# A change to a kernel

A Trainium2 kernel in raw Bass. Each change is traced through the code before it is run; then its result is given, and at the end why.

## The inputs

From the reference program:

~~~python
D_MODEL = 1024
BATCH = 1
SEQ = 256
DEPTH = 2
HEAD_DIM = 64
FOX_HEADS = 4
NSA_HEADS = 6
NSA_KV_HEADS = 2
DSA_HEADS = 6
MIX_WIDTH = (FOX_HEADS + NSA_HEADS + DSA_HEADS) * HEAD_DIM
ROPE_THETA = 10000.0
Q_BLOCK = 128
NSA_Q_BLOCK = 64
CMP_LEN = 32
CMP_STRIDE = 16
CMP_HIDDEN = 2 * HEAD_DIM
SEL_BLOCK = 64
SEL_TOPN = 16
WINDOW = 512
IDX_HEADS = 4
IDX_DIM = 64
DSA_TOPK = 256
N_EXPERTS = 64
N_GROUPS = 8
TOPK_GROUPS = 4
MOE_TOPK = 8
EXPERT_DIM = 256
SHARED_DIM = 256
ROUTED_SCALE = 2.5
MOE_BLOCK = 256
ALPHA = (2 * DEPTH) ** 0.25
BETA = (8 * DEPTH) ** -0.25
LN_EPS = 1e-5
NEG = -1e30
FORCE = 1e6
N_IN = sum(width for _, width in SEGMENTS)
kernel_name = 'hybrid_fox_nsa_dsa_moe_deepnorm'
_drawn_inputs = setup_inputs
def setup_inputs(seed: int = 0) -> dict:
    key = jax.random.key(seed)
    ks = jax.random.split(key, 24)
    def nrm(k, shape, scale):
        return jax.random.normal(k, shape, jnp.float32) * scale
    L = DEPTH
    return {
        'x': nrm(ks[0], (BATCH, SEQ, D_MODEL), 1.0),
        'w_in': nrm(ks[1], (L, D_MODEL, N_IN), D_MODEL ** -0.5),
        'fox_forget_bias': 3.0 + nrm(ks[2], (L, FOX_HEADS), 0.5),
        'cmp_pos_k': nrm(ks[3], (L, CMP_LEN, HEAD_DIM), 0.1),
        'cmp_w1_k': nrm(ks[4], (L, CMP_LEN * HEAD_DIM, CMP_HIDDEN), (CMP_LEN * HEAD_DIM) ** -0.5),
        'cmp_w2_k': nrm(ks[5], (L, CMP_HIDDEN, HEAD_DIM), CMP_HIDDEN ** -0.5),
        'cmp_pos_v': nrm(ks[6], (L, CMP_LEN, HEAD_DIM), 0.1),
        'cmp_w1_v': nrm(ks[7], (L, CMP_LEN * HEAD_DIM, CMP_HIDDEN), (CMP_LEN * HEAD_DIM) ** -0.5),
        'cmp_w2_v': nrm(ks[8], (L, CMP_HIDDEN, HEAD_DIM), CMP_HIDDEN ** -0.5),
        'w_out': nrm(ks[9], (L, MIX_WIDTH, D_MODEL), MIX_WIDTH ** -0.5 * BETA),
        'ln1_g': 1.0 + nrm(ks[10], (L, D_MODEL), 0.01),
        'ln1_b': nrm(ks[11], (L, D_MODEL), 0.01),
        'w_router': nrm(ks[12], (L, D_MODEL, N_EXPERTS), D_MODEL ** -0.5),
        'b_router': nrm(ks[13], (L, N_EXPERTS), 0.01),
        'w_gate': nrm(ks[14], (L, N_EXPERTS, D_MODEL, EXPERT_DIM), D_MODEL ** -0.5),
        'w_up': nrm(ks[15], (L, N_EXPERTS, D_MODEL, EXPERT_DIM), D_MODEL ** -0.5),
        'w_down': nrm(ks[16], (L, N_EXPERTS, EXPERT_DIM, D_MODEL), EXPERT_DIM ** -0.5 * BETA),
        'ws_gate': nrm(ks[17], (L, D_MODEL, SHARED_DIM), D_MODEL ** -0.5),
        'ws_up': nrm(ks[18], (L, D_MODEL, SHARED_DIM), D_MODEL ** -0.5),
        'ws_down': nrm(ks[19], (L, SHARED_DIM, D_MODEL), SHARED_DIM ** -0.5 * BETA),
        'ln2_g': 1.0 + nrm(ks[20], (L, D_MODEL), 0.01),
        'ln2_b': nrm(ks[21], (L, D_MODEL), 0.01),
    }
def setup_inputs(seed=0):
    import zlib
    import numpy as np
    out = dict(_drawn_inputs(seed))
    spreads = {}
    factors = {'cmp_pos_k': 4.265}
    for name, (base, spread) in spreads.items():
        noise = np.random.default_rng([zlib.crc32(name.encode()), seed]).standard_normal(out[name].shape)
        drawn = base * np.exp(spread * noise) if base else spread * noise
        out[name] = jnp.asarray(drawn.astype(out[name].dtype))
    for name, factor in factors.items():
        out[name] = (out[name] * factor).astype(out[name].dtype)
    return out
~~~

## The kernel

This version passes the check below. Parts that the changes do not touch are left out, as marked.

~~~python
import numpy as np
import concourse.bass as bass
from concourse import mybir
from contextlib import ExitStack
F32 = mybir.dt.float32
F32R = mybir.dt.float32r
BF16 = mybir.dt.bfloat16
I32 = mybir.dt.int32
ALU = mybir.AluOpType
ACT = mybir.ActivationFunctionType
AX = mybir.AxisListType.X
P = 128
DEPTH, D, T = 2, 1024, 256
TT = T // P
KD = D // P
HD = 64
# ... lines 17 to 19 left out
PIECE = 256
N_IN_PIECES, N_OUT_PIECES = 11, 4
CROWS = 32
FROWS = 32
RING = 5
STREAM = [("in", c) for c in range(7)] + [("cmp", 0), ("cmp", 1)] + [("in", c) for c in range(7, 11)] + [("out", n) for n in range(4)]
SPLIT_IN = [n for n, (what, c) in enumerate(STREAM) if what == "in" and c >= 2]
SPLIT_OUT = [n for n, (what, c) in enumerate(STREAM) if what == "out"]
SPLIT = SPLIT_IN + SPLIT_OUT
HI_RING = 4
LAST_IN_SLOT = STREAM.index(("in", 10)) % RING
assert LAST_IN_SLOT not in [n % RING for n in SPLIT_OUT]
LO_VECTOR = (2, 3, 6, 14, 15, 16)
LO_POOL = [n for n in SPLIT if n not in LO_VECTOR]
CMP_LEN, CMP_STRIDE = 32, 16
NC = (T - CMP_LEN) // CMP_STRIDE + 1
CPAIRS = CMP_LEN // 2
TOPK = min(256, T // 4)
NE, EF = 64, 256
# ... lines 39 to 41 left out
PAIRS = NE // 2
# ... lines 43 to 49 left out
EW = KD * 2 * EF + (EF // P) * D
EGU = KD * 2 * EF
QUARTERS, HALVES = 4, 2
CHUNKS = QUARTERS + HALVES
# ... lines 54 to 79 left out
class Order:
    def __init__(self, eng, sem):
        self.eng, self.sem, self.n = eng, sem, 0
    def mark(self, ins):
        self.n += 1
        ins.then_inc(self.sem, 1)
    def link(self, ins):
        self.mark(ins)
        self.eng.wait_ge(self.sem, self.n)
    def settle(self):
        if self.n:
            self.eng.wait_ge(self.sem, self.n)
    def restart(self):
        self.settle()
        self.eng.sem_clear(self.sem)
        self.n = 0
def build(nc, x, x_t, first, pieces, rows, small, moe_w, ws, router, lnw, consts, out):
    ctx = ExitStack()
    with ctx:
        at = [(nc.sbuf_base + 63) // 64 * 64]
        def place(name, shape, dt=F32, where=None):
            size = int(np.prod(shape[1:])) * (2 if dt == BF16 else 4)
            size = (size + 31) // 32 * 32
            start = at[0] if where is None else where[0]
            t = nc.alloc_sbuf_tensor_at(name, shape, dt, offset=start)
            if where is None:
                at[0] += size
            else:
                where[0] += size
            return t
        ex = [place(f"expert_weights{s}", [P, CHUNKS, 2, EW // CHUNKS]) for s in range(2)]
        sp_at = [at[0] - 8 * EW]
        hi_ring = place("piece_hi", [P, HI_RING, KD, PIECE], F32R, where=sp_at)
        x_hi = place("x_hi", [P, KD, T], F32R, where=sp_at)
        x_lo = place("x_lo", [P, KD, T], F32R, where=sp_at)
        assert sp_at[0] <= at[0]
        ring_at = at[0]
        piece = [place(f"piece{s}", [P, KD, PIECE]) for s in range(RING)]
        lo_ring = place("piece_lo", [P, RING, KD, PIECE], F32R, where=[ring_at])
        piece_lo = [lo_ring[:, s] for s in range(RING)]
        moe_at, ring_end = [ring_at], at[0]
# ... lines 121 to 126 left out
        assert at[0] - shared_at == EW * 4
        ln_at = at[0]
        prob = place("prob", [P, 2, 2, 3 * P])
        probT = [place("probT0", [P, 2, 3 * P]), place("probT1", [P, 2, 3 * P], where=[shared_at + 4 * 16 * T])]
        c_rows = place("c_rows", [P, 2, T], where=[ln_at + 4 * 2 * 3 * P])
# ... lines 132 to 134 left out
        rtmp = place("rtmp", [P, 2, 3 * P], where=[ln_at])
# ... lines 136 to 166 left out
        assert at[0] <= nc.sbuf_usable_end
        cmask_f = place("cmask_f", [P, P], where=score_at)
        wsh = place("shared_weights", [P, EW], where=[shared_at])
        lnp = place("ln_rows", [P, 2, D], where=[ln_at])
        ra = [route_at]
        wr = place("router_w", [P, KD, NE], where=ra)
        rt = place("route", [P, 5, TT, NE], where=[ln_at + 4 * 2 * D + 0])
        SLOT = 4 * KD * PIECE
        xs1 = [place(f"x_part{j}_1", [P, D], BF16, where=moe_at) for j in range(3)]
        xgT = place("gathered", [P, KD, P], F32, where=moe_at)
        hot = [place(f"hot{s}", [P, TT, 2, SLOTS], BF16, where=moe_at) for s in range(2)]
        h_sb = place("h_sb", [P, EF], F32, where=moe_at)
        hT = place("hT", [P, EF // P, P], F32, where=moe_at)
        sig = place("sig", [P, EF], F32, where=moe_at)
# ... lines 181 to 191 stand in the diff
        gw2 = place("gate_weights", [P, TT, NE, 3], BF16, where=ra)
        gwr = place("gate_rest", [P, NE], F32, where=ra)
        gwp = [place(f"pair_gates{s}", [P, TT, 6], BF16, where=ra) for s in range(2)]
        gslot = place("gate_slot", [P, 2], F32, where=ra)
        flag = place("overflow", [1, 1], I32, where=ra)
        rsm = place("route_small", [P, 40], F32, where=ra)
        slb = place("selected_bits", [P, TT, NE], BF16, where=ra)
        upperb = place("upper_bits", [P, P], BF16, where=ra)
        assert ra[0] <= route_at + 4 * 2 * CPAIRS * CROWS + 4 * PIECE, ra[0] - route_at
        sh_at = [ln_at + 4 * (2 * D + 5 * TT * NE)]
        rest0_at = list(sh_at)
        shT = place("shared_hT", [P, 2, T], F32, where=sh_at)
        shS = place("shared_sig", [P, 2, T], F32, where=sh_at)
        assert sh_at[0] <= route_at
        rest = [place("x_rest0", [P, D], F32, where=rest0_at), place("x_rest1", [P, D], F32, where=[ring_at + 4 * SLOT])]
# ... lines 207 to 213 left out
        def at(s, n, layers_back=0):
            return s, n + (here[0] - layers_back) * per_layer[s]
# ... lines 216 to 219 left out
        piece_ld = [sem(f"piece_loaded{s}", 16 * len(range(s or RING, len(STREAM), RING))) for s in range(RING)]
        gu_ld = [[sem(f"gate_up_quarter{q}_loaded{s}", 16 * PAIRS // 2 - 16 * (q == 0 and s == 0)) for s in range(2)] for q in range(QUARTERS)]
        ahead_ld = sem("quarter_ahead_loaded", 16)
        dn_ld = [[sem(f"down_half{c}_loaded{s}", 16 * PAIRS // 2) for s in range(2)] for c in range(HALVES)]
        small_ld, ln_ld, ws_ld, wr_ld = sem("smalls_loaded", 32), sem("ln_rows_loaded", 32), sem("shared_loaded", 16), sem("router_loaded", 16)
        xt_ps, xt_sb = sem("x_transposed", 8), sem("xT_ready", 8)
        proj = sem("projected", 2 * N_IN_PIECES)
# ... lines 227 to 239 left out
        mix = sem("mixed", 2 * TT)
# ... lines 241 to 258 left out
        main, overs = Sweep("main_", PAIRS), [Sweep(f"over{l}_", 0) for l in range(DEPTH)]
# ... lines 260 to 262 left out
        hi_ready, lo_dve, lo_pool = sem("piece_hi_ready", len(SPLIT)), sem("piece_lo_by_vector", len(LO_VECTOR)), sem("piece_lo_by_gpsimd", len(LO_POOL))
        heads_split = sem("heads_split", KD)
        def piece_count(n):
            return 16 * (n // RING + (n % RING > 0))
# ... lines 267 to 271 left out
        def hi_free(eng, n):
            q = SPLIT.index(n)
            if q >= HI_RING:
                what, c = STREAM[SPLIT[q - HI_RING]]
                assert what == "in"
                eng.wait_ge(*at(proj, 2 * c + 2))
        def flat_piece(t):
            return t[:, :, :].rearrange("p k c -> p (k c)")
        def hi_slot(n):
            return (SPLIT.index(n) - SPLIT.index(SPLIT_OUT[0])) % HI_RING
        def hi_of(n):
            return hi_ring[:, hi_slot(n)]
# ... lines 284 to 306 left out
        def normalised(eng, second, t, layers_back=0):
            eng.wait_ge(*at(ln_done, second * TT + t + 1, layers_back))
        def copy_xT(act, first, t, banks, layers_back=0):
            for g in range(2):
                act.wait_ge(*at(xt_ps, first + 2 * t + g + 1, layers_back))
                act.copy(xT[:, 4 * g:4 * g + 4, t * P:(t + 1) * P], banks[g].rearrange("p (k c) -> p k c", k=4)).then_inc(xt_sb, 1)
        def first_half(eng, layer, half):
            ks = slice(half * KD // 2, (half + 1) * KD // 2)
            return eng.dma_start(piece[0][:, ks, :], first[layer, half].rearrange("p (k c) -> p k c", k=KD // 2)).then_inc(first_piece[half], 16)
        with nc.Block() as block:
            @block.sync
            def _(sp):
                for layer in range(DEPTH):
                    here[0] = layer
                    over, over_ld = overs[layer], over_lds[layer]
                    def of(t):
                        return t[layer:layer + 1]
                    def load_first(to, n, half=None):
                        if n == 0:
                            return first_half(sp, to, half)
                        return sp.dma_start(piece[n][:, :, :], pieces[to, n].rearrange("p (k c) -> p k c", k=KD))
                    def load_piece(n):
                        if n >= RING:
                            what, m = STREAM[n - RING]
                            if what == "in":
                                sp.wait_ge(*at(proj, 2 * m + 2))
                            else:
                                sp.wait_ge(*at(hid, 1))
                        sp.dma_start(piece[n % RING][:, :, :],
                                     of(pieces)[0, n].rearrange("p (k c) -> p k c", k=KD)).then_inc(piece_ld[n % RING], 16)
                    def chunk(pair, j):
                        return of(moe_w)[0, bass.ds(pair, 1), j].rearrange("n p (e c) -> p (n e) c", e=2)
                    def load_chunk(s, j, pair):
                        ld = gu_ld[j] if j < QUARTERS else dn_ld[j - QUARTERS]
                        sp.dma_start(ex[s][:, j, :, :], chunk(pair, j)).then_inc(ld[s], 16)
                    def refill(s, pair, chunks=range(CHUNKS)):
                        for j in chunks:
                            if j < QUARTERS:
                                sp.wait_ge(*at(main.gu, QUARTERS * (pair - 2) + j + 1))
                            else:
                                sp.wait_ge(*at(main.dn, HALVES * (pair - 2) + j - QUARTERS + 1))
                            load_chunk(s, j, pair)
                    if layer == 0:
                        for g in range(2):
                            sp.dma_start(xT[:, 4 * g:4 * g + 4, :], x_t[g]).then_inc(x_ld[g], 16)
                        load_first(0, 1).then_inc(piece_ld[1], 16)
                        sp.dma_start(rope_cs[:, :, :, :], consts["rope"]).then_inc(rope_ld, 16)
                        load_first(0, 2).then_inc(piece_ld[2], 16)
                        sp.dma_start(ident[:, :], consts["ident"]).then_inc(once, 16)
                        load_first(0, 3).then_inc(piece_ld[3], 16)
                        for dst, src in ((cmask_f[:, :], consts["cmask"]), (misc_c[:, :], consts["misc"]), (upper[:, :, :], consts["upper"])):
                            sp.dma_start(dst, src).then_inc(once, 16)
                        load_first(0, 4).then_inc(piece_ld[4], 16)
                    sp.dma_start(smalls[:, :], of(small).rearrange("l p c -> p (l c)")).then_inc(small_ld, 16)
                    sp.dma_start(biases[:, :], of(rows)[0].partition_broadcast(P)).then_inc(small_ld, 16)
                    if layer == 0:
                        sp.dma_start(x_sb[:, :, :], x.rearrange("b (t p) d -> p (b t) d", p=P)).then_inc(rows_ld, 16)
                    for n in range(RING, N_IN_PIECES + 2 + N_OUT_PIECES):
# ... lines 365 to 383 stand in the diff
                    refill(1, 3)
                    refill(0, 4, range(1, CHUNKS))
                    refill(1, 5)
# ... lines 387 to 392 stand in the diff
                        sp.wait_ge(*at(combined, 2 * TT))
                        with sp.Fori(0, ROUNDS - 1) as r:
                            with sp.Fori(0, PAIRS) as n:
                                sp.wait_ge(*at(over.sc, r * PAIRS + n + 1))
                                sp.dma_start(ex[0][:, :, :, :].rearrange("p j e c -> p j (e c)"), of(moe_w)[0, bass.ds(n, 1)].rearrange("n j p c -> p (n j) c")).then_inc(over_ld, 16)
                        sp.wait_ge(*at(over.sc, (ROUNDS - 1) * PAIRS + 1))
                        if layer + 1 < DEPTH:
                            for g in range(2):
                                load_first(layer + 1, 0, g)
                            for n in range(1, RING):
                                load_first(layer + 1, n).then_inc(piece_ld[n], 16)
                    with sp.Else():
                        if layer + 1 < DEPTH:
                            sp.wait_ge(*at(main.gat, 2 * PAIRS))
                            for n in (2, 3):
                                load_first(layer + 1, n).then_inc(piece_ld[n], 16)
# ... lines 409 to 411 left out
                            for n in (1, 4):
                                load_first(layer + 1, n).then_inc(piece_ld[n], 16)
                        else:
                            sp.nop()
                for t in range(TT):
                    for c in range(1 + t):
                        cols = slice(c * 512, (c + 1) * 512) if t else slice(0, D)
                        sp.wait_ge(*at(ln_done, TT + 1 + t + c))
                        sp.dma_start(out[0, t * P:(t + 1) * P, cols], x_sb[:, t, cols]).then_inc(stored, 16)
                sp.wait_ge(stored, 16 * 3)
            @block.tensor
            def _(pe):
                for layer in range(DEPTH):
                    here[0] = layer
                    over, over_ld = overs[layer], over_lds[layer]
                    def three_products(out_, n, t, ks, opens=True):
                        cols = slice(t * P, (t + 1) * P)
                        hi, lo = hi_of(n), piece_lo[n % RING]
                        for k in ks:
                            pe.matmul(out_, x_hi[:, k, cols], hi[:, k, :], start=(k == 0 and opens), stop=False, skip_group_check=True)
                            pe.matmul(out_, x_hi[:, k, cols], lo[:, k, :], start=False, stop=False, skip_group_check=True)
                            mm = pe.matmul(out_, x_lo[:, k, cols], hi[:, k, :], start=False, stop=(k == KD - 1), skip_group_check=True)
                        return mm
                    def project_tile(c, t, ks=range(KD)):
                        n = STREAM.index(("in", c))
                        if t == 0 and ks[0] == 0:
# ... lines 438 to 440 left out
                            else:
                                pe.wait_ge(*at(piece_ld[n % RING], piece_count(n)))
# ... lines 443 to 447 left out
                        else:
                            for k in range(KD):
                                mm = pe.matmul(ps_proj(c, t), xT[:, k, t * P:(t + 1) * P], piece[n % RING][:, k, :],
                                               start=(k == 0), stop=(k == KD - 1))
                        if ks[-1] == KD - 1:
                            mm.then_inc(proj, 1)
# ... lines 454 to 468 left out
                    def pair_dots(b0, b1, tq, tk, more=True):
                        for q, (a, w) in enumerate(((0, P), (P, 2 * P))):
                            for h, b in ((0, b0), (1, b1)):
                                r = slice(h * HD, (h + 1) * HD)
# ... lines 473 to 489 left out
                    def cmp_hidden():
                        pe.wait_ge(*at(c_ready, 2))
                        for kv in range(2):
                            n = STREAM.index(("cmp", kv))
                            pe.wait_ge(*at(piece_ld[n % RING], piece_count(n)))
                        pe.wait_ge(*at(pad_ready, 1))
                        pe.wait_ge(*at(blk_ready, 2))
                        for i in range(CPAIRS):
                            for kv in range(2):
                                n = STREAM.index(("cmp", kv))
                                w1 = piece[n % RING][:, :, :].rearrange("p k c -> p (k c)")
# ... lines 501 to 578 left out
                    def add_values(v):
                        what, u = TURNS[v]
                        pe.wait_ge(*at(pt_sb, v + 1))
                        if what == "unit":
                            kind, o, i = UNITS[u]
                            first, last = kind != "win", kind not in ("slc", "win")
# ... lines 585 to 599 left out
                    def project_first(t, g):
                        for k in range(4 * g, 4 * g + 4):
                            mm = pe.matmul(ps_proj(0, t), xT[:, k, t * P:(t + 1) * P], piece[0][:, k, :], start=(k == 0), stop=(k == KD - 1))
                        if g == 1:
                            mm.then_inc(proj, 1)
# ... lines 605 to 685 left out
                    def out_product(t, c, ks):
                        cols = slice(t * P, (t + 1) * P)
                        first = SPLIT_OUT[2 * c]
# ... lines 689 to 719 left out
                    for k in range(early_k, KD):
                        pe.wait_ge(*at(heads_split, k + 1))
                        for c in range(2):
                            mm = out_product(0, c, (k,))
                            if k == KD - 1:
                                mm.then_inc(mix, 1)
                    for c in range(2):
                        out_product(1, c, range(KD)).then_inc(mix, 1)
# ... lines 728 to 834 left out
                    def step(s, n, i, first=False, last=False, opens=False, part=None, parts_read=0, from_ahead=False):
# ... lines 836 to 846 left out
                        if not last:
                            if not first:
                                pe.wait_ge(*at(main.yl, 2 * n))
                            gather(main, 1 - s, n + 2)
                            pe.wait_ge(*at(main.hotT, n + 1))
                            turn_slots(main, 1 - s)
                        if last:
                            add_back(main, 1 - s, n)
                        turn_h(main, n + 1)
                        if part is not None:
                            shared_part(part)
                        if not first and not last:
                            add_back(main, 1 - s, n, opens=opens)
                        if not last:
                            pe.wait_ge(*at(main.xg, 2 * (n + 2)))
                        down(main, ex[s], n + 1, loaded=[(dn_ld[c][s], 16 * i + 16) for c in range(HALVES)])
                    pe.wait_ge(*at(split_b, TT))
                    pe.wait_ge(*at(split_c, TT))
                    gather(main, 0, 1)
                    for n in range(3):
                        step(n % 2, n, n // 2, first=(n == 0), opens=(n == 1), from_ahead=(n == 2))
# ... lines 868 to 875 left out
                    step(1, PAIRS - 1, PAIRS // 2 - 1, last=True)
                    add_back(main, 1, PAIRS, last=True)
                    more = pe.value_load(flag[0:1, 0:1], min_val=0, max_val=1)
                    with pe.If(more > 0):
                        pe.nop().then_inc(over.sc, 1)
# ... lines 881 to 890 left out
                    with pe.Else():
                        pe.nop()
            @block.scalar
            def _(act):
                own = Order(act, act_own)
                for layer in range(DEPTH):
# ... lines 897 to 902 left out
                    def read_plain(c):
                        for t in range(TT):
                            act.wait_ge(*at(proj, 2 * c + t + 1))
                            ps, slot = ps_proj(c, t), (2 * c + t) % 4
                            if c == 2:
                                act.copy(vbuf[:, t, 0:V_S], ps[:, 0:V_S]).then_inc(out_act, 1)
                            elif c == 6:
                                act.copy(vbuf[:, t, V_F:V_F + PIECE], ps).then_inc(out_act, 1)
                            elif c == 3:
                                act.wait_ge(*at(turned, 2 + t + 1))
                                act.copy(hq[:, slot, 0:P], ps[:, 0:P]).then_inc(hq_act, 1)
                                act.copy(vbuf[:, t, V_S:V_S + P], ps[:, P:2 * P]).then_inc(out_act, 1)
                            else:
                                if c == 5:
                                    act.wait_ge(*at(turned, 4 + t + 1))
                                act.copy(hq[:, slot, :], ps).then_inc(hq_act, 1)
                    def read_turned(c):
                        for t in range(TT):
# ... lines 921 to 923 left out
                            cols = slice(t * P, (t + 1) * P)
                            halves = (slice(0, HD), slice(HD, P))
                            if c == 1:
                                for src, n in ((0, T_IK), (1, T_DK)):
                                    for dst in range(2):
                                        own.mark(act.copy(qkT[halves[dst], n, cols], b[halves[src], 0:P]))
                            elif c in TILE_OF:
                                n = TILE_OF[c]
                                src = b[:, 0:2 * P].rearrange("p (a c) -> p a c", a=2)
                                if c in (4, 7, 10):
                                    own.mark(act.activation(qkT[:, n:n + 2, cols], src, ACT.Copy, scale=SCALE))
                                elif c in (8, 9):
                                    own.mark(act.activation(qkT[:, n, cols], src[:, 0], ACT.Copy, scale=SCALE))
                                    own.mark(act.copy(qkT[:, n + 1, cols], src[:, 1]))
                                else:
                                    own.mark(act.copy(qkT[:, n:n + 2, cols], src))
                            if c in (1, 3):
                                kv, o = (0, P) if c == 1 else (1, 0)
                                lo = 1 if t == 0 else 0
                                for g in range(GRP):
                                    own.mark(act.copy(cmpT[0:HD, kv, g, cols], b[halves[g], o:o + P]))
                                    own.mark(act.copy(cmpT[HD:P, kv, g, t * P + lo - 1:(t + 1) * P - 1], b[halves[g], o + lo:o + P]))
                            own.settle()
                            act.nop().then_inc(turned_out, 1)
# ... lines 948 to 953 left out
                    def misc():
                        own.settle()
# ... lines 956 to 963 left out
                        act.wait_ge(*at(dots_free, 4))
                        if layer == 0:
                            act.wait_ge(once, 16 * 4)
                        for j in range(2):
                            act.activation(c_rows[:, j, :], bank[6][:, 0:T], ACT.Identity, scale=row_mix[:, 2 * j:2 * j + 1],
                                           bias=row_mix[:, 2 * j + 1:2 * j + 2]).then_inc(c_ready, 1)
                    def split_hi(n):
# ... lines 971 to 976 stand in the diff
                    else:
                        act.wait_ge(*at(main.dn, 2 * PAIRS, 1))
                        split_hi(2)
                        deviation(3, (0, 1), 1)
                        split_hi(3)
                        for t in range(TT):
                            copy_xT(act, 4, t, (bank[4 + 2 * t], bank[5 + 2 * t]), 1)
                    for g in range(2):
                        if layer == 0:
                            act.wait_ge(x_ld[g], 16)
                        else:
                            act.wait_ge(*at(xt_sb, 7 + g, 1))
                        act.copy(x_hi[:, 4 * g:4 * g + 4, :], xT[:, 4 * g:4 * g + 4, :]).then_inc(xhi_ready, 1)
                    if layer == 0:
                        split_hi(2)
# ... lines 992 to 1000 stand in the diff
                    relu_dots(0)
                    read_plain(4)
                    relu_dots(1)
                    read_turned(3)
                    split_hi(9)
                    read_plain(5)
                    fox_rows_out()
                    read_turned(4)
                    split_hi(10)
                    read_plain(6)
                    read_turned(5)
                    split_hi(11)
                    def exps(u):
# ... lines 1014 to 1016 left out
                        for h in range(2):
                            for q, (a, w) in enumerate(((0, P), (P, 2 * P))):
                                c = 2 * h + q
                                own.mark(act.activation(prob[:, u % 2, h, a:a + w], bank[score_bank(u) + h][:, a:a + w], ACT.Exp,
                                                        bias=sm_neg[:, u % 2, c:c + 1], accum_out=sm_sum[:, u % 2, c:c + 1]))
                        own.settle()
                        act.nop().then_inc(e_ready, 1)
                    def heads_out(v):
                        what, u = TURNS[v]
                        kind, o, _ = UNITS[u] if what == "unit" else ("cmp", 2 + u, 0)
                        if kind in ("fox", "dsa", "cmp"):
                            act.wait_ge(*at(pv, v + 1))
                            act.copy(xT[:, o, :], head_out(o)).then_inc(o_sb, 1)
                    def probs_out(v):
                        what, u = TURNS[v]
                        act.wait_ge(*at(pt_ps, v + 1))
                        if v >= 2:
                            act.wait_ge(*at(pv, v - 1))
                        if what == "unit":
                            own.mark(act.copy(probT[v % 2][:, :, :], banks[:, 4:6, 0:3 * P]))
                        else:
                            own.mark(act.copy(probT[v % 2][0:NC, :, :].rearrange("p h c -> p (h c)")[:, 0:2 * T], bank[4][0:NC, :]))
                        own.settle()
# ... lines 1040 to 1049 stand in the diff
                    act.wait_ge(*at(hg_ps, 1))
                    act.copy(hgT[:, :], bank[7][:, P:P + 2 * CROWS]).then_inc(hg_sb, 1)
                    probs_out(1)
                    act.wait_ge(*at(kv_ps, 1))
                    act.copy(kcT[:, 0:NC], bank[6][:, 0:NC]).then_inc(kv_sb, 1)
                    act.copy(vc_sb[0:NC, :, :], bank[6][0:NC, 64:64 + P].rearrange("p (g c) -> p g c", g=GRP)).then_inc(kv_sb, 1)
                    split_hi(SPLIT_OUT[1])
                    heads_out(1)
                    read_turned(8)
                    exps(2)
                    read_turned(9)
                    act.wait_ge(*at(sc_sub, 1))
                    act.activation(pc[:, :, :, 0:NC], pc[:, :, :, 0:NC], ACT.Exp).then_inc(sc_exp, 1)
                    split_hi(SPLIT_OUT[2])
                    exps(3)
                    probs_out(2)
# ... lines 1066 to 1073 stand in the diff
                        probs_out(v)
                        heads_out(v - 1)
# ... lines 1076 to 1081 stand in the diff
                        act.activation(rt[:, 0, t, :], bank[5][:, t * NE:(t + 1) * NE], ACT.Sigmoid).then_inc(lg_exp, 1)
                    def split_again(t):
                        act.wait_ge(*at(split_rest, t + 1))
                        act.copy(xs[1][t][:, :], rest[t][:, :]).then_inc(split_b, 1)
                    deviation(1, (0,))
                    split_x(0)
                    copy_xT(act, 0, 0, (bank[4], bank[5]))
                    split_again(0)
# ... lines 1090 to 1102 left out
                    def read_gathered(sw, par, k):
                        act.wait_ge(*at(sw.gat, 2 * k - 1))
                        act.copy(xgT[:, 0:4, :], A[:, :].rearrange("p (k c) -> p k c", k=4)).then_inc(sw.xg, 1)
# ... lines 1106 to 1110 left out
                    def step(s, n, last=False, part=None):
                        sigmoid(main, n + 1)
                        if not last:
                            read_gathered(main, 1 - s, n + 2)
                        if part is not None and part[0] == "up":
                            _, f, t = part
                            act.wait_ge(*at(sh_ps, UPS_DONE[n] + 1))
                            act.copy(shT[:, f - 2, t * P:(t + 1) * P], C[:, 0:P]).then_inc(sh_up, 1)
                        y_high(main, s, n + 1)
                    read_gathered(main, 0, 1)
# ... lines 1121 to 1129 left out
                    step(1, PAIRS - 1, last=True)
# ... lines 1131 to 1138 left out
                    with act.Else():
                        act.nop()
# ... lines 1141 to 1143 left out
            def _(pool):
                own = Order(pool, pool_own)
                G = nc.gpsimd
                for layer in range(DEPTH):
# ... lines 1148 to 1150 left out
                    else:
                        for t in range(TT):
                            normalised(pool, 1, t, 1)
                    G.memset(blkT[:, :, :, GRP * NC:CROWS].rearrange("p a i c -> p (a i) c"), 0.0).then_inc(pad_ready, 1)
                    def split_lo(n):
                        pool.wait_ge(*at(hi_ready, SPLIT.index(n) + 1))
                        for k in range(KD):
                            own.mark(G.tensor_tensor(piece_lo[n % RING][:, k, :], piece[n % RING][:, k, :],
                                                     hi_of(n)[:, k, :].bitcast(F32), ALU.subtract))
                        own.settle()
                        pool.nop().then_inc(lo_pool, 1)
                    for n in LO_POOL:
                        split_lo(n)
                    pool.wait_ge(*at(proj, 2 * N_IN_PIECES))
# ... lines 1165 to 1168 left out
                    quarters = [slice(q * 256, (q + 1) * 256) for q in range(4)]
                    for t in range(TT):
                        pool.wait_ge(*at(split_a, t + 1))
                        for cols in quarters:
                            own.mark(G.tensor_tensor(rest[t][:, cols], x_sb[:, t, cols], xs[0][t][:, cols], ALU.subtract))
                        own.settle()
                        pool.nop().then_inc(split_rest, 1)
                        pool.wait_ge(*at(split_b, t + 1))
                        for cols in quarters:
                            own.mark(G.tensor_tensor(xs[2][t][:, cols], rest[t][:, cols], xs[1][t][:, cols], ALU.subtract))
                        own.settle()
                        pool.nop().then_inc(split_c, 1)
# ... lines 1181 to 1184 left out
            def _(dve):
                own = Order(dve, dve_own)
                V = nc.vector
                for layer in range(DEPTH):
                    here[0] = layer
                    over = overs[layer]
                    def rotate(c, tiles=range(TT)):
                        for t in tiles:
                            j = 2 * TURNED.index(c) + t
                            slot = (2 * c + t) % 4
                            dve.wait_ge(*at(proj, 2 * c + t + 1))
# ... lines 1196 to 1207 left out
                            dve.nop().then_inc(out_dve, 1)
                            own.link(V.tensor_tensor(hq[:, slot, :], hq[:, slot, :], rope_tmp[:, :], ALU.add))
                            dve.nop().then_inc(hq_dve, 1)
# ... lines 1211 to 1228 left out
                    def index_sum(i):
                        for h in range(2):
# ... lines 1231 to 1239 left out
                            dve.nop().then_inc(dots_free, 1)
# ... lines 1241 to 1255 left out
                    def blocks(kv):
# ... lines 1257 to 1259 left out
                        half = CMP_STRIDE // 2
# ... lines 1261 to 1267 left out
                        dve.nop().then_inc(blk_ready, 1)
                    def split_lo(n):
                        dve.wait_ge(*at(hi_ready, SPLIT.index(n) + 1))
                        V.tensor_tensor(flat_piece(piece_lo[n % RING]), flat_piece(piece[n % RING]),
                                        flat_piece(hi_of(n)).bitcast(F32), ALU.subtract).then_inc(lo_dve, 1)
# ... lines 1273 to 1281 left out
                    if layer == 0:
# ... lines 1283 to 1287 left out
                        dve.nop().then_inc(masks_ready, 1)
# ... lines 1289 to 1294 left out
                    def maxima(u):
# ... lines 1296 to 1301 left out
                        dve.nop().then_inc(m_ready, 1)
                    gv = gates[:, :, :].rearrange("p t (b g r) -> p b r g t", b=3, g=GRP)
                    def normalise(u):
# ... lines 1305 to 1316 left out
                        dve.nop().then_inc(p_ready, 1)
# ... lines 1318 to 1354 left out
                    dve.nop().then_inc(sc_sub, 1)
# ... lines 1356 to 1363 left out
                    def split_out(i, half):
                        n, cols = SPLIT_OUT[i], slice(half * SLOT // 8, (half + 1) * SLOT // 8)
                        dve.wait_ge(*at(hi_ready, SPLIT.index(n) + 1))
# ... lines 1367 to 1375 left out
                    for u in range(4, NU):
# ... lines 1377 to 1379 left out
                        if u in (6, 8):
                            own.settle()
                            dve.nop().then_inc(lo_dve, 1)
# ... lines 1383 to 1391 left out
                    def add_sublayer(t, c, sublayer):
                        xx = x_sb[:, t, c * 512:(c + 1) * 512]
                        own.link(V.scalar_tensor_tensor(xx, xx, ALPHA, sublayer, ALU.mult, ALU.add))
                        own.mark(V.bn_stats(ln_s[:, t, c * 6:c * 6 + 6], xx))
                    def centre(second, t, cols):
                        dve.wait_ge(*at(ln_ld, 16 * (second + 1)))
                        xx = x_sb[:, t, cols]
                        own.mark(V.scalar_tensor_tensor(xx, xx, ln_s[:, t, 12:13], lnp[:, 0, cols], ALU.subtract, ALU.mult))
                    def stretch(t, cols):
                        own.settle()
                        xx = x_sb[:, t, cols]
                        V.scalar_tensor_tensor(xx, xx, ln_s[:, t, 18:19], lnp[:, 1, cols], ALU.mult, ALU.add).then_inc(ln_done, 1)
                    whole, halves = slice(0, D), (slice(0, 512), slice(512, D))
                    def deviations(second, tiles):
                        own.settle()
                        for t in tiles:
                            own.mark(V.bn_aggr(ln_s[:, t, 12:14], ln_s[:, t, 0:12]))
                        own.settle()
# ... lines 1410 to 1423 left out
                    for t in range(TT):
                        for c in range(2):
                            dve.wait_ge(*at(mix, 2 * t + c + 1))
# ... lines 1427 to 1432 left out
                    for t in range(TT):
                        dve.wait_ge(*at(lg_exp, t + 1))
                        own.link(V.tensor_tensor(sb[:, t, :], sg[:, t, :], biases[:, FOX:FOX + NE], ALU.add))
                        for g in range(NGRP):
                            own.mark(V.max(best[:, t, g * 8:(g + 1) * 8], sb[:, t, g * 8:(g + 1) * 8]))
                        own.settle()
# ... lines 1439 to 1449 left out
                    dve.nop().then_inc(sel_ready, 1)
# ... lines 1451 to 1461 left out
                    def pair_gates(par, n):
                        own.link(V.tensor_copy(gwp[par][:, :, :].rearrange("p t (e h) -> p t e h", e=2), gw2[:, :, bass.ds(n * 2, 2), :]))
                    def one_hot(sw, par, n):
                        V.tensor_tensor(hot[par][:, :, :, :], iota1.unsqueeze(1).unsqueeze(1).broadcast_to([P, TT, 2, SLOTS]),
                                        rk[:, :, bass.ds(n * 2, 2)].unsqueeze(3).broadcast_to([P, TT, 2, SLOTS]), ALU.is_equal).then_inc(sw.hot, 1)
# ... lines 1467 to 1469 left out
                    def read_hotT(sw, par, k):
                        dve.wait_ge(*at(sw.gts, k))
                        own.mark(V.tensor_copy(hotT[par][:, :], R_hot))
                        for q in range(2 * TT):
                            rows_, e = slice(q * SLOTS, (q + 1) * SLOTS), q % 2
                            own.mark(V.tensor_reduce(gslot[rows_, par:par + 1], R[rows_, P + 3 * e:P + 3 * e + 3], AX, ALU.add))
                        own.settle()
                        dve.nop().then_inc(sw.hotT, 1)
# ... lines 1478 to 1480 left out
                        V.tensor_tensor(h_sb[:, :], sig[:, :], C[:, EF:2 * EF], ALU.mult).then_inc(sw.h, 1)
                    def read_hT(sw, k):
                        dve.wait_ge(*at(sw.ht_ps, k))
                        V.tensor_copy(hT[:, :, :].rearrange("p f c -> p (f c)"), R[:, T:T + EF]).then_inc(sw.ht, 1)
                    def y_low(sw, par, k):
                        for c in range(2):
                            dve.wait_ge(*at(sw.yh, 2 * k + (c - 1)))
# ... lines 1488 to 1494 stand in the diff
                        if not last:
                            read_gathered(main, 1 - s, n + 2)
                        read_hT(main, n + 1)
                        if not last:
                            if not first:
                                dve.wait_ge(*at(main.sc, n))
                            read_hotT(main, 1 - s, n + 2)
                        y_low(main, s, n + 1)
# ... lines 1503 to 1508 stand in the diff
                    own.link(V.tensor_reduce(rsm[:, 0:TT], gw, AX, ALU.add))
                    own.link(V.reciprocal(rsm[:, 2:2 + TT], rsm[:, 0:TT]))
                    read_gathered(main, 0, 1)
# ... lines 1512 to 1517 stand in the diff
                    dve.nop().then_inc(routed_ready, 1)
                    read_hotT(main, 0, 1)
                    step(0, 0, first=True)
                    with dve.Fori(0, PAIRS // 2 - 1) as i:
                        step(1, 2 * i + 1)
                        step(0, 2 * i + 2)
                    more = dve.value_load(flag[0:1, 0:1], min_val=0, max_val=1)
                    step(1, PAIRS - 1, last=True)
                    dve.wait_ge(*at(main.sc, PAIRS - 1))
                    own.restart()
                    with dve.If(more > 0):
                        with dve.Fori(0, ROUNDS - 1) as r:
# ... lines 1530 to 1532 left out
                            with dve.Fori(0, PAIRS) as n:
                                k = r * PAIRS + n + 1
                                dve.wait_ge(*at(over.sc, k))
                                pair_gates(0, n)
                                one_hot(over, 0, n)
# ... lines 1538 to 1544 left out
                    with dve.Else():
                        dve.nop()
# ... lines 1547 to 1552 left out
                    for cols in halves if layer == DEPTH - 1 else (whole,):
                        centre(1, 1, cols)
                        stretch(1, cols)
def shape_constants():
    i = np.arange(P)
    tok = np.arange(T)
    half = HD // 2
    inv = np.float32(10000.0) ** (-np.arange(half, dtype=np.float32) * np.float32(2.0 / HD))
# ... lines 1561 to 1564 left out
    last = np.arange(NC) * CMP_STRIDE + CMP_LEN - 1
    vis = last[None, :] <= tok[:, None]
    cvis = np.zeros((T, 16), np.float32)
    cvis[:, :NC] = np.where(vis, 0.0, NEG)
# ... lines 1569 to 1572 left out
    return {
        "ident": np.eye(P, dtype=np.float32),
        "cmask": np.where(i[None, :] <= i[:, None], 0.0, NEG).astype(np.float32),
        "upper": (tok[:, None] <= tok[None, :]).astype(np.float32).reshape(TT, P, T).transpose(1, 0, 2).copy(),
# ... lines 1577 to 1579 left out
    at, off = {}, 0
# ... lines 1581 to 1583 left out
        at[name] = np.arange(off, off + width)
# ... lines 1585 to 1599 left out
def lay_out(inputs):
    g = {k: np.asarray(v) for k, v in inputs.items()}
    L = DEPTH
    def by_partition(w):
        return w.reshape(L, -1, P, w.shape[-1]).transpose(0, 2, 1, 3)
    npieces = N_IN_PIECES + 2 + N_OUT_PIECES
    pieces = np.zeros((L, npieces, P, KD, PIECE), np.float32)
    w_in = by_partition(g["w_in"])
    for c, cols in enumerate(column_order()):
        n = STREAM.index(("in", c))
        pieces[:, n, :, :, :len(cols)] = w_in[:, :, :, cols]
# ... lines 1611 to 1617 left out
    first = pieces[:, 0].reshape(L, P, 2, -1).transpose(0, 2, 1, 3)
# ... lines 1619 to 1622 left out
    lnw = np.stack([np.concatenate([g["ln1_g"], g["ln1_b"]], 1), np.concatenate([g["ln2_g"], g["ln2_b"]], 1)], 1)
    def expert(gate, up, down):
        n = gate.shape[0]
        o = np.empty((n, P, EW), np.float32)
# ... lines 1627 to 1633 left out
    return {
        "x": g["x"], "x_t": g["x"].reshape(T, 2, KD // 2, P).transpose(1, 3, 2, 0), "first": first, "pieces": pieces.reshape(L, npieces, P, KD * PIECE), "rows": rows, "small": small,
# ... lines 1636 to 1652 left out
~~~

## The check

Each version is built for the chip and then run in the instruction-level simulator with its race detector on. The run must end, and the outputs must be finite and agree with the reference within bounds. A version can fail by a data race, a semaphore race, a deadlock, NaN or inf, wrong values, a read of memory that it has not written, or a refusal by the build. The simulator fills memory that was never written with NaN and refuses most reads of bytes that still belong to an earlier tile.

## Change 1, to the kernel above

~~~diff
--- before.py
+++ after.py
@@ -181,11 +181,12 @@
         hotT = [place(f"hotT{s}", [P, P], F32R, where=moe_at) for s in range(2)]
         assert moe_at[0] <= ring_at + LAST_IN_SLOT * SLOT
         moe_at[0] = ring_at + LAST_IN_SLOT * SLOT
+        ahead = place("first_quarter_ahead", [P, 2, EW // CHUNKS], F32, where=moe_at)
+        moe_at[0] = ring_at + 3 * SLOT
         xs0 = [place(f"x_part{j}_0", [P, D], BF16, where=moe_at) for j in range(3)]
-        assert moe_at[0] <= ring_at + (LAST_IN_SLOT + 1) * SLOT
+        assert moe_at[0] <= ring_at + 4 * SLOT
         xs = [[xs0[j], xs1[j]] for j in range(3)]
-        moe_at[0] = ring_at + 3 * SLOT
-        ahead = place("first_quarter_ahead", [P, 2, EW // CHUNKS], F32, where=moe_at)
+        moe_at[0] = ring_at + 4 * SLOT
         y_hi = place("y_hi", [P, D], F32R, where=moe_at)
         y_lo = place("y_lo", [P, D], F32R, where=moe_at)
         assert moe_at[0] <= ring_end
@@ -365,19 +366,19 @@
                         load_piece(n)
                     for j in range(CHUNKS):
                         load_chunk(0, j, 0)
+                    sp.wait_ge(*at(proj, 2 * N_IN_PIECES))
+                    sp.dma_start(ahead[:, :, :], chunk(2, 0)).then_inc(ahead_ld, 16)
                     sp.wait_ge(*at(o_sb, 8))
                     sp.dma_start(lnp[:, :, :].rearrange("p a d -> p (a d)"),
                                  of(lnw)[0, 0].partition_broadcast(P)).then_inc(ln_ld, 16)
                     sp.dma_start(wr[:, :, :].rearrange("p k e -> p (k e)"), of(router)[0]).then_inc(wr_ld, 16)
                     sp.dma_start(wsh[:, :], of(ws)[0]).then_inc(ws_ld, 16)
+                    sp.wait_ge(*at(mix, 2 * TT - 1))
+                    for j in range(2):
+                        load_chunk(1, j, 1)
                     sp.wait_ge(*at(mix, 2 * TT))
-                    for j in range(CHUNKS):
+                    for j in range(2, CHUNKS):
                         load_chunk(1, j, 1)
-                    sp.dma_start(ahead[:, :, :], chunk(2, 0)).then_inc(ahead_ld, 16)
-                    for t in range(TT):
-                        normalised(sp, 0, t)
-                    sp.dma_start(lnp[:, :, :].rearrange("p a d -> p (a d)"),
-                                 of(lnw)[0, 1].partition_broadcast(P)).then_inc(ln_ld, 16)
                     sp.wait_ge(*at(main.gu, 1))
                     load_chunk(0, 0, 4)
                     refill(0, 2, range(1, CHUNKS))
@@ -387,6 +388,10 @@
                     with sp.Fori(3, PAIRS // 2) as i:
                         for s in range(2):
                             refill(s, 2 * i + s)
+                    for t in range(TT):
+                        normalised(sp, 0, t)
+                    sp.dma_start(lnp[:, :, :].rearrange("p a d -> p (a d)"),
+                                 of(lnw)[0, 1].partition_broadcast(P)).then_inc(ln_ld, 16)
                     sp.wait_ge(*at(routed_ready, 1))
                     more = sp.value_load(flag[0:1, 0:1], min_val=0, max_val=1)
                     with sp.If(more > 0):
@@ -971,6 +976,14 @@
                         act.wait_ge(*at(piece_ld[n % RING], piece_count(n)))
                         hi_free(act, n)
                         act.copy(flat_piece(hi_of(n)), flat_piece(piece[n % RING])).then_inc(hi_ready, 1)
+                    def split_last_hi(half):
+                        n, cols = SPLIT_OUT[3], slice(half * SLOT // 8, (half + 1) * SLOT // 8)
+                        act.wait_ge(*at(piece_ld[n % RING], piece_count(n)))
+                        hi_free(act, n)
+                        own.mark(act.copy(flat_piece(hi_of(n))[:, cols], flat_piece(piece[n % RING])[:, cols]))
+                        if half:
+                            own.settle()
+                            act.nop().then_inc(hi_ready, 1)
                     if layer == 0:
                         for g in range(2):
                             first_half(act, 0, g)
@@ -992,9 +1005,9 @@
                         split_hi(3)
                     read_turned(0)
                     split_hi(4)
-                    split_hi(5)
                     read_plain(2)
                     read_turned(1)
+                    split_hi(5)
                     misc()
                     read_plain(3)
                     split_hi(6)
@@ -1040,10 +1053,10 @@
                         act.nop().then_inc(pt_sb, 1)
                     exps(0)
                     split_hi(12)
+                    probs_out(0)
                     act.wait_ge(*at(gelu_u, 1))
                     act.activation(hgelu[:, 1, :], hgelu[:, 1, :], ACT.Exp, scale=1.0).then_inc(gelu_e, 1)
                     split_hi(SPLIT_OUT[0])
-                    probs_out(0)
                     exps(1)
                     heads_out(0)
                     read_turned(7)
@@ -1066,8 +1079,9 @@
                     probs_out(3)
                     exps(4)
                     probs_out(4)
-                    split_hi(SPLIT_OUT[3])
+                    split_last_hi(0)
                     read_turned(10)
+                    split_last_hi(1)
                     for v, (what, u) in list(enumerate(TURNS))[5:]:
                         if what == "unit" and u + 1 < NU:
                             exps(u + 1)
@@ -1076,6 +1090,7 @@
                     heads_out(len(TURNS) - 1)
                     def split_x(t):
                         normalised(act, 0, t)
+                        act.wait_ge(*at(mix, 2 * TT - 1 + t))
                         act.copy(xs[0][t][:, :], x_sb[:, t, :]).then_inc(split_a, 1)
                     def router_out(t):
                         act.wait_ge(*at(logits, t + 1))
@@ -1488,7 +1503,7 @@
                             V.scalar_tensor_tensor(y_lo[:, c * 512:(c + 1) * 512], (A, B)[c][:, :], gslot[:, par:par + 1],
                                                    y_hi[:, c * 512:(c + 1) * 512].bitcast(F32), ALU.mult, ALU.subtract).then_inc(sw.yl, 1)
                     def step(s, n, first=False, last=False):
-                        if not last:
+                        if not first and not last:
                             pair_gates(1 - s, n + 1)
                             one_hot(main, 1 - s, n + 1)
                         silu(main, n + 1)
@@ -1503,6 +1518,7 @@
                         own.restart()
                     own.restart()
                     one_hot(main, 0, 0)
+                    one_hot(main, 1, 1)
                     dve.wait_ge(*at(sh_exp, 1))
                     s_all = shS[:, :, :].rearrange("p f c -> p (f c)")
                     V.tensor_tensor(s_all, s_all, bank[6], ALU.mult).then_inc(sh_gate, 1)
@@ -1512,6 +1528,7 @@
                     for t in range(TT):
                         gate_parts(t)
                     pair_gates(0, 0)
+                    pair_gates(1, 1)
                     dve.wait_ge(*at(ranks, 2))
                     own.link(V.tensor_reduce(rsm[0:1, 8:9], bank[7][0:1, T:T + TT * NE], AX, ALU.max))
                     own.link(V.tensor_scalar(flag[0:1, 0:1], rsm[0:1, 8:9], float(SLOTS) + 0.5, None, ALU.is_gt))
~~~

### Trace

1. Hunks in order.
 - Placement: `ahead` moves to ring slot 2 and `xs0` to slot 3. `y_hi` and `y_lo` start at slot 4.
 - sync: the `ahead` DMA goes earlier, behind `proj` 22. Chunks 0 and 1 of `ex[1]` go behind `mix` 3, chunks 2 to 5 stay behind `mix` 4. The second `lnp` load goes behind the refill loop.
 - scalar: `split_last_hi` is new. `split_hi(5)` moves later and `probs_out(0)` earlier. The last split is in two halves around `read_turned(10)`. `split_x` gains a `mix` wait.
 - vector: `one_hot(main, 1, 1)` and `pair_gates(1, 1)` leave step 0 and run before it.

2. Sizes. EW = 8·2·256 + 2·1024 = 6144, so EW // CHUNKS = 1024 and `ahead` is 2·1024·4 = 8192 bytes. SLOT = 4·8·256 = 8192. `ahead` fills slot 2 exactly. `xs0` is 3·2048 = 6144 bytes and passes `assert moe_at[0] <= ring_at + 4 * SLOT`. `y_hi` plus `y_lo` are 8192 bytes and end at `ring_end`. The part below slot 2: four row groups share 128 rows in `read_hotT`, so SLOTS is 32. The sum is 6144 + 4096 + 2·256 + 3·1024 + 2·512 = 14848, under 16384. The layout builds.

3. Does `ahead` land on live bytes? STREAM puts in0..in6 at 0..6, cmp at 7 and 8, in7..in10 at 9..12, out at 13..16. Slot 2 holds 2, 7 and 12. `lo_ring` lies on the same bytes as the pieces. Piece 12 is read by ACT (`split_hi(12)`), then rewritten by GpSimd (12 is in `LO_POOL`), then read by the projection of c = 10. `proj` 22 is the last projection, and it depends on both splits. The DMA waits `at(proj, 2 * N_IN_PIECES)`, which is 22. That closes the write.

4. Can that wait stop the sync queue for ever? Before it, pieces up to 16 and `ex[0]` chunks are already issued. Piece 16 itself needs only `proj` 20 (STREAM[11] is in9). Nothing that the projections need stands behind the new wait.

5. The next layer's use of slots 2 and 3: the Else branch loads `for n in (2, 3)` after `main.gat` 64. The first-quarter read is in step 2 on TensorE (`from_ahead=(n == 2)`). The slot 3 gathers are over at 64. The Trainium skill's TensorE page says matmuls start and complete in program order, so 64 covers both. Both slots share one wait, so swapping the tenants does no harm. The overflow branch reloads only after its own last `over.sc`.

6. `xs0` in slot 3: piece 13 is there. `out_product` takes `first = SPLIT_OUT[2 * c]`, so c = 0 uses pieces 13 and 14 (slots 3 and 4), c = 1 uses 15 and 16 (slots 0 and 1). `mix` counts t0c0, t0c1, t1c0, t1c1. `normalised(act, 0, 0)` shows only `mix` 2, at which slot 3 is still being read for t = 1. The line `act.wait_ge(*at(mix, 2 * TT - 1 + t))` gives 3 for t = 0, the last reader of slot 3, and 4 for t = 1, whose `xs1` lies in slot 0. The later writers of `xs0` follow through `split_a` and `split_b`. TensorE issues the t = 1 products before the later work, with no need of `split_a`, so the added wait is met.

7. `ex[1]`: 8·EW = 49152 bytes hold `hi_ring` (32768), `x_hi` and `x_lo` (8192 each). Chunk j is 8192 bytes, so chunks 0 and 1 are hi slots 0 and 1. `hi_slot` gives 0, 1, 2, 3 for 13, 14, 15, 16. The early pair overwrites only what c = 0 read, complete at `mix` 3. Chunks 2 to 5 cover hi slots 2 and 3, `x_hi` and `x_lo`, and wait for 4. Each completion keeps its own semaphore.

8. The second `lnp` load: the removed place had `normalised(sp, 0, t)`, and the moved lines keep it. Did the refills lean on it? They wait on `main.gu` and `main.dn`, which come later than routing. The reader is `centre(1, ...)` with `ln_ld` 32, after the sweep. The refills need only TensorE progress, never that centre. No cycle and the count stays 32.

9. `split_hi(5)`: the SPLIT order 2, 3, 4, 5, 6 is kept, so `hi_ready` numbers hold, and index 3 needs no `hi_free`. Could `read_turned(1)` need c = 5 projected? The other calls pair turned 0 with split 4, 3 with split 9 (c = 7), 4 with split 10 (c = 8), 5 with split 11 (c = 9). A turn four pieces back precedes the projection, and turned 1 before c = 5 fits. The tensor order is left out.

10. `probs_out(0)` before the `gelu_u` wait: it waits `pt_ps` 1, which needs `normalise(0)` on vector. If vector waited for `gelu_e` before that, the two would lock. Those lines (1318 to 1354) are left out. In the printed ACT order only `hg_ps`, after `exps(1)` and `read_turned(7)`, uses the gelu result. `split_hi(13)` now comes later, and its consumers are the out products. No visible cycle, but this is an open order.

11. `split_last_hi`: half·SLOT // 8 gives columns 0..1024 and 1024..2048 of 2048. `hi_free` for index 12 waits for in10, `proj` 22. The first half is marked. `read_turned(10)` settles, and the second half settles again before `nop().then_inc(hi_ready, 1)`. That nop follows a wait on completions, so it does not run ahead of the copies. The total is still 13. `split_out(3, ...)` on vector waits 13, so it must follow `rotate(10)`. Loop lines 1367 to 1379 are partly left out, but `lo_dve` at u = 6 and 8 puts the last piece late, while turned 10 is read after `probs_out(4)`.

12. `one_hot(main, 1, 1)`: `hot[1]` is in slot 1, whose last reader is `mix` 4, long passed on vector. `main.hot` gives 1, 2, then steps 1 to 30 give 3 to 32. Still 32. Step 0 no longer issues it, and step 1 writes pair 2 into parity 0 as earlier.

13. Formerly `main.hot` 2 also proved `gwp[1]` written, as `pair_gates` came first. Now `hot` 2 comes before `pair_gates(1, 1)`. Could TensorE read `gwp[1]` too soon? Pair 0 always had this order: `one_hot(main, 0, 0)` precedes `pair_gates(0, 0)`, so its reader needs a later signal, and the one after it is `routed_ready`. `pair_gates(1, 1)` is linked, hence complete, before that nop. The second slot turn comes after the first on TensorE's queue. The exact wait is not printed.

14. Operands: the new ACT copy has the same F32 to F32R form in SBUF as `split_hi`. `bass.ds(2, 2)` is what step 0 used.

15. Weighing. Every memory move has a printed wait. The riskiest new access is the write of `xs0` into slot 3, closed by the `mix` 3 wait in `split_x`. What remains is the hidden order around `gelu_e` and the hidden gate wait, where a failure would be a deadlock or a race. Neither is shown by a printed line, so the forecast is a pass.

Verdict before the run: it passes the check (chance of passing: 78 in 100).

### Result

The version passed the check. It also gave the right result on a Trainium2 chip.

## Why change 1 passed

A near version failed with a data race:

~~~text
RaceCondition: Single-core race (core 0)
READ(pair_gates1_123) without proper synchronization with prior op WRITE(pair_gates1_123) which is DVE instruction #293, but this READ is only synchronized with DVE instructions through #292.
Prior Instruction I-9726 : DVE TensorCopy out=[dt.bfloat16@pair_gates1_123_set:[[12, 128], [1, 12]]] in=[dt.bfloat16@gate_weights_120_set+6:[[384, 128], [192, 2], [1, 6]]]  update:S[vector_order]++1
[cut]
~~~

From that version to this one:

~~~diff
--- before.py
+++ after.py
@@ -1504,8 +1504,7 @@
                                                    y_hi[:, c * 512:(c + 1) * 512].bitcast(F32), ALU.mult, ALU.subtract).then_inc(sw.yl, 1)
                     def step(s, n, first=False, last=False):
-                        if not last:
+                        if not first and not last:
                             pair_gates(1 - s, n + 1)
-                            if not first:
-                                one_hot(main, 1 - s, n + 1)
+                            one_hot(main, 1 - s, n + 1)
                         silu(main, n + 1)
                         if not last:
@@ -1530,4 +1529,5 @@
                         gate_parts(t)
                     pair_gates(0, 0)
+                    pair_gates(1, 1)
                     dve.wait_ge(*at(ranks, 2))
                     own.link(V.tensor_reduce(rsm[0:1, 8:9], bank[7][0:1, T:T + TT * NE], AX, ALU.max))
~~~

The easiest place to break is `gwp[1]`. The change issues `one_hot(main, 1, 1)` before step 0, so `main.hot` 2 no longer comes after `pair_gates(1, 1)` and cannot vouch for it. In `pair_gates`, `own.link` raises only the vector engine's own order semaphore and makes vector wait; it tells the reader nothing. A later vector increment must cover the copy.

In TensorE's `step`, `pe.wait_ge(*at(main.hotT, n + 1))` stands directly before `turn_slots(main, 1 - s)`. For n = 0 it asks for 1, which the nop ending `read_hotT(main, 0, 1)` posts. Here `pair_gates(1, 1)` follows `pair_gates(0, 0)`, ahead of both the `routed_ready` nop and that `hotT` nop, so the wait covers it.

The near version left `pair_gates(1 - s, n + 1)` in step 0, directly after `read_hotT(main, 0, 1)`. The message fits: the write of `pair_gates1_123` is DVE #293, and the read is synchronised only through #292, likely by that nop. The reader is not named; it is likely the second slot turn, whose body is left out. The rule, that in this kernel another engine's read is ordered only with vector instructions its waits reach, fits the message.

The moves of `ahead`, `xs0` and the early `ex[1]` chunks hold by `proj` 22, the added `mix` wait in `split_x`, and `mix` 3.

The trace in hindsight. The forecast was right. Step 13 decided it: it found that `main.hot` 2 stopped proving `gwp[1]` written and that the copy now completes before `routed_ready`. It missed the closest cover. Its "The exact wait is not printed" is false in that `pe.wait_ge(*at(main.hotT, n + 1))` is printed just before `turn_slots(main, 1 - s)`; the body of `turn_slots` and the first lines of `step` are left out. `hotT` 1 is posted after `pair_gates(1, 1)`. The result settles step 13's doubt, and also step 10's open order around `gelu_e` and step 9's left-out tensor order: no deadlock. Steps 10 and 11 rested partly on left-out vector lines. Step 10 names only the out products as consumers of the later `split_hi(13)`; GpSimd's `split_lo(13)` waits for it too, since 13 is in `LO_POOL`, but it is the last piece there and delays no other split. The byte sums, the slots and the counts 22, 3, 13 and 32 recount correctly.

To carry over. When a signalling instruction is hoisted ahead of a write that used to precede it, check that the reader still waits on some later increment from the writing engine, and place the write before that increment, with the writing engine's own wait for the write in between if the increment is on a nop.
